# A change to a kernel

A Trainium2 kernel in raw Bass. Each change is traced through the code before it is run; then its result is given, and at the end why.

## The inputs

From the reference program:

~~~python
D_MODEL = 1024
BATCH = 1
SEQ = 256
DEPTH = 2
MIX_WIDTH = D_MODEL
HEAD_DIM = 64
ATTN_WIDTH = D_MODEL // 2
N_Q_HEADS = ATTN_WIDTH // HEAD_DIM
N_KV_HEADS = N_Q_HEADS // 4
KV_WIDTH = N_KV_HEADS * HEAD_DIM
WINDOW = 128
BLOCK = 128
ROPE_THETA = 500000.0
ROPE_DIM = HEAD_DIM // 4
CONV_WIDTH = D_MODEL // 4
CONV_K = 3
POOL_WIDTH = D_MODEL // 4
POOL_WINDOWS = (2, 4, 8, 16)
POOL_GROUP = POOL_WIDTH // len(POOL_WINDOWS)
IN_WIDTH = ATTN_WIDTH + 2 * KV_WIDTH + 3 * CONV_WIDTH + POOL_WIDTH
IN_SPLITS = (ATTN_WIDTH,
             ATTN_WIDTH + KV_WIDTH,
             ATTN_WIDTH + 2 * KV_WIDTH,
             ATTN_WIDTH + 2 * KV_WIDTH + CONV_WIDTH,
             ATTN_WIDTH + 2 * KV_WIDTH + 2 * CONV_WIDTH,
             ATTN_WIDTH + 2 * KV_WIDTH + 3 * CONV_WIDTH)
PEER_HEADS = 8
PEER_NKEYS = 128
PEER_EXPERTS = PEER_NKEYS * PEER_NKEYS
PEER_QDIM = 256
PEER_TOPK = 16
PEER_CHUNK = 128
EPS = 1e-6
MASK_VALUE = -1e30
N_A_LAYERS = DEPTH // 2
D_FF = 2816
def setup_inputs(seed=0):
    out = dict(first_inputs(seed))
    for name, value in second_inputs(seed + 1).items():
        if name != "x":
            out[name + "_2"] = value
    return out
def setup_inputs(seed=0):
    import zlib
    import numpy as np
    out = dict(_drawn_inputs(seed))
    spreads = {}
    factors = {'norm1_g': 2.974,
     'norm2_g': 22.135,
     'q_norm_g': 8.0,
     'k_norm_g': 8.0,
     'attn_sink': 8.0,
     'rg_b_a_2': 64.0,
     'rg_b_x_2': 53.217,
     'pool_scale': 3.328,
     'ffn1_pre_g_2': 7.647,
     'ffn1_post_g_2': 8.0,
     'mix_pre_g_2': 4.591,
     'mix_post_g_2': 5.218,
     'ffn2_pre_g_2': 7.686,
     'ffn2_post_g_2': 8.0,
     'rg_conv_b_2': 2.679,
     'kv_norm_g_2': 6.375}
    for name, (base, spread) in spreads.items():
        noise = np.random.default_rng([zlib.crc32(name.encode()), seed]).standard_normal(out[name].shape)
        drawn = base * np.exp(spread * noise) if base else spread * noise
        out[name] = __import__('jax').numpy.asarray(drawn.astype(out[name].dtype))
    for name, factor in factors.items():
        out[name] = (out[name] * factor).astype(out[name].dtype)
    return out
~~~

## The kernel

This version passes the check below. Parts that the changes do not touch are left out, as marked.

~~~python
from contextlib import ExitStack
import numpy as np
import concourse.bass as bass
from concourse import mybir
ALU = mybir.AluOpType
ACT = mybir.ActivationFunctionType
F32 = mybir.dt.float32
F32R = mybir.dt.float32r
I32 = mybir.dt.int32
U32 = mybir.dt.uint32
AX_X = mybir.AxisListType.X
P = 128
SEQ = 256
D = 1024
KC = D // P
TILES = SEQ // P
DEPTH = 2
# ... lines 18 to 20 left out
HEAD = 64
# ... lines 22 to 28 left out
PADDED = SEQ + 2 * PAD
ATTN_W = Q_HEADS * HEAD
KV_W = KV_HEADS * HEAD
# ... lines 32 to 46 left out
SUPER = 4
# ... lines 48 to 50 left out
SLOTS = 4
SLOT = 4096
N = 512
def program(nc, A, out):
    with ExitStack() as ctx:
# ... lines 56 to 76 left out
        c_act = sb("c_act", [P, KC])
# ... lines 78 to 91 left out
        bias_pad = sb("bias_pad", [P, D])
# ... lines 93 to 159 left out
        mod = c1(6 * D, "p (s d) -> p s d", s=6)
# ... lines 161 to 217 left out
        BLK = 256
# ... lines 219 to 221 left out
        SHIFT1, SCALE1, GATE1, SHIFT2, SCALE2, GATE2 = range(6)
        ADA_PAIR = 2 * D
        ADA_PAIRS = KC // 2
        def ada_piece(v):
            at = v // SLOTS * ADA_PAIR
            return ring[:, v % SLOTS, at:at + ADA_PAIR].rearrange("p (k n) -> p k n", n=D)
# ... lines 228 to 277 left out
        c_act_ready = sem("c_act_ready")
        ada_in = [sem(f"ada_in{u}") for u in range(SLOTS)]
        ada_free = [sem(f"ada_free{u}") for u in range(SLOTS)]
        bias_free = sem("bias_free")
        segment_ready = sem("segment_ready")
        spread_for_act, spread_for_dve = sem("spread_for_act"), sem("spread_for_dve")
# ... lines 284 to 290 left out
        bias_in = sem("bias_in")
# ... lines 292 to 333 left out
        gu_summed = sums_ready
        rnn_rows_in, rnn_cols_ready = sem("rnn_rows_in"), sem("rnn_cols_ready")
        rnn_zeroed, rnn_w_in = sem("rnn_zeroed"), sem("rnn_w_in")
        abs_ready, exp_ready, decay_ready = sem("abs_ready"), sem("exp_ready"), sem("decay_ready")
        rec_in_ready, rec_ready = sem("rec_in_ready"), sem("rec_ready")
# ... lines 339 to 344 stand in the diff
        c_summed, c_ready, c_back, neg_c_ready = sem("c_summed"), sem("c_ready"), sem("c_back"), sem("neg_c_ready")
        x_final = sem("x_final")
        out_stored = sem("out_stored")
        act_steps, dve_steps, pool_steps = sem("act_steps"), sem("dve_steps"), sem("pool_steps")
        def fan(eng, s):
            eng.drain().then_inc(s, 1)
        class Count:
            def __init__(self):
                self.value = 0
            def next(self):
                self.value += 1
                return self.value
# ... lines 357 to 359 left out
            def reset(self):
                value, self.value = self.value, 0
                assert value
                return value
# ... lines 364 to 382 left out
        def _(sp):
            sp.dma_start(c_cols[:], A["c"].rearrange("o (p k) -> p (o k)", k=KC)).then_inc(c_loaded, 16)
            sp.dma_start(pos_i[:], A["positions"].rearrange("o (t p) -> (o t) p", p=P)).then_inc(pos_loaded, 16)
            def load(n, parts, given=slot_in):
                sp.wait_ge(slot_free[n % SLOTS], 1)
                sp.sem_inc(slot_free[n % SLOTS], -1)
                for off, rows, k, m, src in parts:
                    sp.dma_start(ring[0:rows, n % SLOTS, off:off + k * m].rearrange("p (k m) -> p k m", k=k), src).then_inc(given[n % SLOTS], 16)
            def load_gain(l, name, gain, given, free):
# ... lines 392 to 399 stand in the diff
                bias_row(l, segment, bias_pad)
            def segment_piece(l, segment, q, v):
                src = A["w_ada"][l].rearrange("(p k) n -> p k n", k=KC)
                sp.dma_start(ada_piece(v), src[:, 2 * q:2 * q + 2, segment * D:(segment + 1) * D]).then_inc((plain_in + ada_in)[v], 16)
            def later_piece(l, segment, q):
                sp.wait_ge(ada_free[q], 1)
                sp.sem_inc(ada_free[q], -1)
                segment_piece(l, segment, q, SLOTS + q)
            segment_piece(0, SCALE1, 0, 0)
            sp.wait_ge(bias_free, 2)
            sp.sem_inc(bias_free, -2)
            bias_row(0, SCALE1, bias_pad)
            bias_row(0, SHIFT1, first_pad)
            for q in range(1, ADA_PAIRS):
                segment_piece(0, SCALE1, q, q)
            sp.dma_start(x[:], A["x"].rearrange("o (t p) d -> p (o t) d", p=P)).then_inc(x_loaded, 16)
            load_gain(0, "norm1_g", gain_pre, pre_in, pre_free)
            for q in range(ADA_PAIRS):
                segment_piece(0, SHIFT1, q, SLOTS + q)
            for l in range(DEPTH):
                def of(name):
                    return A[name][l]
# ... lines 422 to 428 left out
                sp.dma_start(mix_rows[0:6, :], A["conv_w"][l:l + 1].rearrange("o k (c p) -> (o k c) p", p=P)).then_inc(pe_params, 16)
                sp.dma_start(mix_rows[6:8, :], A["pool_scale"][l:l + 1].rearrange("o (c p) -> (o c) p", p=P)).then_inc(pe_params, 16)
                sp.dma_start(keys_raw[:], A["peer_keys"][l:l + 1].rearrange("o s k d -> k (o s) d")).then_inc(pe_params, 16)
                groups = A["pool_w"][l:l + 1].rearrange("o (c s) i e -> s i (o c) e", s=2)
                for s in range(2):
                    sp.dma_start(pool_w[HEAD * s:HEAD * s + HEAD, :, HEAD * s:HEAD * s + HEAD], groups[s]).then_inc(pe_params, 16)
                segment_bias(l, GATE1)
                for q in range(ADA_PAIRS):
                    later_piece(l, GATE1, q)
                load_gain(l, "norm2_g", gain_post, post_in, post_free)
                load_in(SLOTS)
                sp.dma_start(qk_gain[:, 0, :], A["q_norm_g"][l:l + 1].to_broadcast([P, HEAD])).then_inc(dve_params, 16)
                sp.dma_start(qk_gain[:, 1, :], A["k_norm_g"][l:l + 1].to_broadcast([P, HEAD])).then_inc(dve_params, 16)
                sp.dma_start(sink[:], A["attn_sink"][l:l + 1].to_broadcast([P, Q_HEADS])).then_inc(dve_params, 16)
                segment_bias(l, SCALE2)
                load_in(SLOTS + 1)
                later_piece(l, SCALE2, 0)
                load_in(SLOTS + 2)
                for q in range(1, ADA_PAIRS):
                    later_piece(l, SCALE2, q)
                w_out = of("w_out").rearrange("(k p) n -> p k n", p=P)
                for slot in (SLOTS - 1, *range(SLOTS - 1)):
                    u = OUT_BLOCKS[slot]
                    load(slot, [(0, P, 2, D, w_out[:, 2 * u:2 * u + 2, :])], plain_in)
# ... lines 453 to 461 stand in the diff
                def load_head(head):
                    slot, half = head_half(l, head)
                    src = w_q[:, :, head * BLK:(head + 1) * BLK]
                    free, given = (slot_free, plain_in) if half == 0 else (ada_free, ada_in)
                    sp.wait_ge(free[slot], 1)
                    sp.sem_inc(free[slot], -1)
                    sp.dma_start(head_weights(l, head), src).then_inc(given[slot], 16)
                load_head(0)
                if l + 1 < DEPTH:
                    segment_bias(l + 1, SCALE1)
                    for q in range(ADA_PAIRS):
                        later_piece(l + 1, SCALE1, q)
                for head in range(1, SLOTS):
                    load_head(head)
                if l + 1 < DEPTH:
                    segment_bias(l + 1, SHIFT1)
                    for q in range(ADA_PAIRS):
                        later_piece(l + 1, SHIFT1, q)
                for head in range(SLOTS, EXPERT_HEADS):
                    load_head(head)
            def gain(name, layer, pre):
                src = A[name][layer:layer + 1, :] if layer is not None else A[name].unsqueeze(0)
                sp.wait_ge(pre_free if pre else post_free, 1)
                sp.sem_inc(pre_free if pre else post_free, -1)
                sp.dma_start((gain_pre if pre else gain_post)[:], src.to_broadcast([P, D])).then_inc(pre_in if pre else post_in, 16)
            def feed_forward(f):
                name, layer = FF_NAMES[f]
                w_g = A[name + "_w_gate_2"][layer].rearrange("(k p) n -> p k n", p=P)
                w_u = A[name + "_w_up_2"][layer].rearrange("(k p) n -> p k n", p=P)
                w_d = A[name + "_w_down_2"][layer].rearrange("(j p) n -> p j n", p=P)
                gain(name + "_pre_g_2", layer, True)
                def chunk(n, j):
                    load(n, [(0, P, KC, P, w_g[:, :, bass.ds(j * P, P)]),
                             (KC * P, P, KC, P, w_u[:, :, bass.ds(j * P, P)]),
                             (2 * KC * P, P, 1, D, w_d[:, bass.ds(j, 1), :])])
# ... lines 497 to 505 left out
            for name, row, count in rows:
                src = A[name][0] if count > 1 else A[name]
                sp.dma_start(rnn_rows[row * R_CHUNKS:(row + count) * R_CHUNKS, :], src.rearrange("k (c p) -> (k c) p", p=RC)).then_inc(rnn_rows_in, 16)
            gain("mix_pre_g_2", 0, True)
            w = A["rg_w_in_2"][0].rearrange("(k p) n -> p k n", p=P)
# ... lines 511 to 514 left out
            w = A["rg_w_out_2"][0].rearrange("(c p) n -> p c n", p=RC)
            for u in range(R_CHUNKS):
                load(first["rnn_out"] + u, [(0, RC, 1, D, w[:, u:u + 1, :])])
            feed_forward(1)
            sp.dma_start(wf[:], A["w_fgate_2"].rearrange("(k p) n -> p k n", p=P)).then_inc(wf_ready, 16)
            sp.dma_start(bf[:], A["b_fgate_2"].unsqueeze(0)).then_inc(wf_ready, 16)
# ... lines 521 to 540 left out
        def _(pool):
            g = nc.gpsimd
            build = Count()
            g.memset(bias_pad[:], 0.0).then_inc(bias_free, 1)
            g.memset(first_pad, 0.0).then_inc(bias_free, 1)
# ... lines 546 to 586 left out
            pool.sem_inc(const_steps, -build.reset())
            pool.sem_inc(tables, 1)
            steps = Count()
            for l in range(DEPTH):
                pool.wait_ge(zc_ready, 1)
                pool.sem_inc(zc_ready, -1)
                g.tensor_tensor(conv_u[:], zc[:, 4:6, :], zc[:, 0:2, :], ALU.mult).then_inc(pool_steps, 1)
                pool.wait_ge(pool_steps, steps.next())
                for cc in range(2):
                    w = [mix_cols[:, 2 * k + cc:2 * k + cc + 1] for k in range(3)]
                    g.tensor_scalar(conv_o[:, cc, :], conv_u[:, cc, :], w[1], None, ALU.mult).then_inc(pool_steps, 1)
                    pool.wait_ge(pool_steps, steps.next())
                    g.tensor_scalar(conv_t[:, cc, 1:SEQ], conv_u[:, cc, 0:SEQ - 1], w[0], None, ALU.mult).then_inc(pool_steps, 1)
                    pool.wait_ge(pool_steps, steps.next())
                    g.tensor_tensor(conv_o[:, cc, 1:SEQ], conv_o[:, cc, 1:SEQ], conv_t[:, cc, 1:SEQ], ALU.add).then_inc(pool_steps, 1)
                    pool.wait_ge(pool_steps, steps.next())
                    g.tensor_scalar(conv_t[:, cc, 0:SEQ - 1], conv_u[:, cc, 1:SEQ], w[2], None, ALU.mult).then_inc(pool_steps, 1)
                    pool.wait_ge(pool_steps, steps.next())
                    g.tensor_tensor(conv_o[:, cc, 0:SEQ - 1], conv_o[:, cc, 0:SEQ - 1], conv_t[:, cc, 0:SEQ - 1], ALU.add).then_inc(pool_steps, 1)
                    pool.wait_ge(pool_steps, steps.next())
                g.tensor_tensor(mixT[:, 4:6, :], conv_o[:], zc[:, 2:4, :], ALU.mult).then_inc(pool_steps, 1)
                pool.wait_ge(pool_steps, steps.next())
                pool.sem_inc(conv_ready, 1)
                g.memset(pool_in[:], 0.0).then_inc(pool_steps, 1)
                pool.wait_ge(pool_steps, steps.next())
                g.tensor_copy(pool_in[:, :, PAD:PAD + SEQ], zc[:, 6:8, :]).then_inc(pool_steps, 1)
                pool.wait_ge(pool_steps, steps.next())
                src, lo, hi = pool_in, 0, PADDED
                for n, w in enumerate(WINDOWS):
# ... lines 616 to 618 left out
                    g.tensor_tensor(dst[:, :, lo:hi], src[:, :, lo - left:hi - left], src[:, :, lo + right:hi + right], ALU.add).then_inc(pool_steps, 1)
                    pool.wait_ge(pool_steps, steps.next())
                    src = dst
                    rows, cc = slice(HEAD * (n % 2), HEAD * (n % 2) + HEAD), n // 2
                    g.tensor_tensor(pooled[rows, cc, :], src[rows, cc, PAD:PAD + SEQ], window_share[rows, cc, :], ALU.mult).then_inc(pool_steps, 1)
# ... lines 624 to 629 stand in the diff
                    pool.wait_ge(u_free, 1)
                    pool.sem_inc(u_free, -1)
                    g.indirect_dma_start(u_place(l, k), None, A["peer_u"],
                                         bass.IndirectOffsetOnAxis(chosen_by[p][:, k:k + 1], 0)).then_inc(u_in[k], 16)
                def v_row(p, k):
                    pool.wait_ge(v_free, 1)
                    pool.sem_inc(v_free, -1)
                    g.indirect_dma_start(v_place(l, k), None, A["peer_v"],
# ... lines 638 to 709 left out
            g.memset(w_gates[0], 0.0).then_inc(pool_steps, 1)
            pool.wait_ge(pool_steps, steps.next())
            g.memset(w_gates[1], 0.0).then_inc(pool_steps, 1)
            pool.wait_ge(pool_steps, steps.next())
            g.memset(rec_in[:, :, 0:CONV_K - 1], 0.0).then_inc(pool_steps, 1)
            pool.wait_ge(pool_steps, steps.next())
            pool.sem_inc(rnn_zeroed, 1)
            for which, name in enumerate(("rg_w_a_2", "rg_w_x_2")):
                src = A[name][0].rearrange("(s b) i d -> b i s d", b=SUPER)
                for b in range(SUPER):
                    lo = b * LRU
                    while lo < (b + 1) * LRU:
                        hi = min((b + 1) * LRU, (lo // RC + 1) * RC)
                        pool.dma_start(w_gates[which][lo % RC:lo % RC + hi - lo, :, lo // RC, b * LRU:(b + 1) * LRU],
                                       src[b, lo - b * LRU:hi - b * LRU]).then_inc(rnn_w_in, 16)
                        lo = hi
            pool.sem_inc(pool_steps, -steps.reset())
# ... lines 727 to 733 left out
        def _(act):
# ... lines 735 to 740 left out
            a.activation(c_act[:], c_cols[:], ACT.Silu).then_inc(c_act_ready, 1)
            def mean_square(source, t, give, squares=junk):
                a.activation(squares, source, ACT.Square, accum_out=mean_sq[:, t:t + 1]).then_inc(act_steps, 1)
                act.wait_ge(act_steps, steps.next())
                a.activation(rms[:, t:t + 1], mean_sq[:, t:t + 1], ACT.Sqrt, bias=eps[:], scale=1.0 / D).then_inc(give, 1)
# ... lines 746 to 749 left out
            def norm_x():
                for t in range(TILES):
                    norm_x_tile(t)
                act.sem_inc(act_steps, -steps.reset())
            def acc_rows(t):
                return ps[:, 2 * t:2 * t + 2, :].rearrange("p b n -> p (b n)")
            def norm_acc(last):
# ... lines 757 to 764 left out
                act.sem_inc(act_steps, -steps.reset())
            def evacuate_hT_tile(t, target, banks):
                for half in range(2):
                    act.wait_ge(hT_turned, 1)
                    act.sem_inc(hT_turned, -1)
                    a.activation(target[:, 4 * half:4 * half + 4, t * P:(t + 1) * P],
                                 ps[:, banks + 2 * t + half, :].rearrange("p (k t) -> p k t", t=P), ACT.Copy).then_inc(hT_ready, 1)
# ... lines 772 to 774 left out
            def high(n, hi, width, dmas=1):
# ... lines 776 to 778 left out
                a.activation(hi[slot][:, 0:width], ring[:, slot, 0:width], ACT.Copy).then_inc(w_hi_ready, 1)
            def bank(j):
                return WORK + j % 4
            def softmax_exps():
                a.activation(table_use[:], eps[:], ACT.Exp).then_inc(act_steps, 1)
                act.wait_ge(act_steps, steps.next())
                for u, (t, heads) in enumerate(attention_units(True)):
# ... lines 786 to 794 left out
                    for half in range(2):
                        act.wait_ge(p_turned, 1)
                        act.sem_inc(p_turned, -1)
                        a.activation(pT2[:, 4 * half:4 * half + 4, :], ps[:, half, :].rearrange("p (i t) -> p i t", t=P),
                                     ACT.Copy).then_inc(pT_ready, 1)
            act.sem_inc(x_ready, TILES)
            def spread(target, bank):
                act.wait_ge(spread_for_act, 1)
                act.sem_inc(spread_for_act, -1)
                a.activation(target, ps[:, bank:bank + 2, :].rearrange("p b n -> p (b n)"), ACT.Copy).then_inc(mod_ready, 1)
            for l in range(DEPTH):
# ... lines 806 to 815 left out
                act.sem_inc(act_steps, -steps.reset())
# ... lines 817 to 827 left out
                def evacuate_qk():
# ... lines 829 to 834 left out
                    for t in range(TILES):
                        act.wait_ge(qk_turned, 1)
                        act.sem_inc(qk_turned, -1)
                        for g in range(KV_HEADS):
                            rows = slice(HEAD * g, HEAD * g + HEAD)
                            a.activation(qTz[rows, GROUP * g:GROUP * g + GROUP, t * P:(t + 1) * P],
                                         ps[rows, 1 + t, :].rearrange("p (c t) -> p c t", t=P), ACT.Copy, scale=HEAD ** -0.5).then_inc(qkT_ready, 1)
                for b in range(IN_BLOCKS):
                    for t in range(2):
# ... lines 844 to 849 left out
                        if b < 2:
                            dst = qk[:, t, 0:Q_HEADS, :].rearrange("p (c g) d -> p g c d", g=KV_HEADS)[:, b]
                            src = ps[:, bank(job), 0:BLK].rearrange("p (c d) -> p c d", d=HEAD)
                        elif b == 2:
                            a.activation(qk[:, t, Q_HEADS:QK, :].rearrange("p h d -> p (h d)"), ps[:, bank(job), 0:KV_W], ACT.Copy)
                            dst, src = v_tok[:, t, :], ps[:, bank(job), KV_W:2 * KV_W]
                        else:
                            dst, src = zc[:, 2 * (b - 3) + t, :], ps[:, bank(job), 0:SEQ]
                        a.activation(dst, src, ACT.Copy).then_inc(job_taken, 1)
# ... lines 859 to 863 left out
                    if b == 4:
                        act.wait_ge(params_turned, 1)
                        act.sem_inc(params_turned, -1)
                        a.activation(mix_cols[:], ps[:, 3, 2 * KEYS:2 * KEYS + 8], ACT.Copy)
                        a.activation(keysT[:].rearrange("p s k -> p (s k)"), ps[:, 3, 0:2 * KEYS], ACT.Copy)
                    if b == 3:
                        act.wait_ge(head_sq_ready, 1)
                        act.sem_inc(head_sq_ready, -1)
                        a.activation(head_rms[:], head_sq[:], ACT.Sqrt, bias=eps[:], scale=1.0 / HEAD).then_inc(head_rms_ready, 1)
# ... lines 873 to 875 left out
                spread(mod[:, GATE1, :], 0)
# ... lines 877 to 885 left out
                def evacuate_pT():
                    for half in range(2):
                        act.wait_ge(p_turned, 1)
                        act.sem_inc(p_turned, -1)
                        a.activation(pT[:, 4 * half:4 * half + 4, :], ps[:, half, :].rearrange("p (i t) -> p i t", t=P),
                                     ACT.Copy).then_inc(pT_ready, 1)
# ... lines 892 to 896 left out
                a.activation(mixT[:, 0:4, 0:P], ps[:, 0, :].rearrange("p (c t) -> p c t", t=P), ACT.Copy).then_inc(mixT_ready, 1)
                act.wait_ge(pool_done, 1)
                act.sem_inc(pool_done, -1)
                for cc in range(2):
                    a.activation(mixT[:, 6 + cc, :], ps[:, 1, cc * SEQ:(cc + 1) * SEQ], ACT.Copy, scale=mix_cols[:, 6 + cc:7 + cc])
                act.wait_ge(attn_turned, 1)
                act.sem_inc(attn_turned, -1)
                a.activation(mixT[:, 0:4, P:SEQ], ps[:, 2, :].rearrange("p (c t) -> p c t", t=P), ACT.Copy).then_inc(mixT_ready, 1)
                a.activation(table_use[:], eps[:], ACT.Sqrt).then_inc(act_steps, 1)
                act.wait_ge(act_steps, steps.next())
                spread(mod[:, SHIFT2, :], 2)
                norm_x_tile(0)
                evacuate_hT_tile(0, hT, WORK)
                norm_x_tile(1)
                act.sem_inc(act_steps, -steps.reset())
                def first_head(t):
                    for c in range(2):
# ... lines 914 to 918 left out
                        a.activation(qpT[:, 0, c, t * P:(t + 1) * P], ps[:, 2 * t, half], ACT.Copy).then_inc(job_taken, 1)
# ... lines 920 to 922 left out
                        a.activation(key_s[:, t * EXPERT_HEADS, c, :], ps[:, 2 * t + 1, half], ACT.Copy).then_inc(job_taken, 1)
# ... lines 924 to 926 left out
                spread(mod[:, GATE2, :], 2)
# ... lines 928 to 930 left out
                def query(head):
                    nonlocal job
                    for c in range(2):
# ... lines 934 to 937 left out
                        a.activation(qpT[:, head % 2, c, :], ps[:, job % 4, 0:SEQ], ACT.Copy).then_inc(job_taken, 1)
                        job += 1
                    fan(act, queries_ready)
                def key_products(head):
# ... lines 942 to 944 left out
                    a.activation(key_s.rearrange("p (t n) h k -> p t n (h k)", t=TILES)[:, :, head, :],
                                 ps[:, job % 4, :].rearrange("p (t k) -> p t k", t=TILES),
                                 ACT.Copy).then_inc(job_taken, 1)
# ... lines 948 to 960 left out
                a.activation(h_rows(0), h[:, 0, :], ACT.Copy).then_inc(h_beside, 1)
# ... lines 962 to 975 left out
                a.activation(h_rows(1), h[:, 1, :], ACT.Copy).then_inc(h_beside, 1)
# ... lines 977 to 985 left out
                act.sem_inc(act_steps, -steps.reset())
# ... lines 987 to 996 left out
                else:
                    act.sem_inc(act_steps, -steps.reset())
            def high_ff(n):
                high(n, w_hi_slots, FF_SLOT, 3)
            def high_third(n, third):
# ... lines 1002 to 1006 left out
                a.activation(w_hi[:, slot, part], ring[:, slot, part], ACT.Copy).then_inc(w_hi_ready, 1)
            def high_block(n):
                high(n, w_hi_slots, KC * BLK)
            def high_rnn(n):
# ... lines 1011 to 1014 left out
                a.activation(rnn_hi[0:rows, slot, 0:width], ring[0:rows, slot, 0:width], ACT.Copy).then_inc(w_hi_ready, 1)
            def feed_forward(f, ahead, beside=None):
# ... lines 1017 to 1031 left out
                if f != 2:
                    norm_x_tile(1)
                    act.sem_inc(act_steps, -steps.reset())
# ... lines 1035 to 1058 left out
            a.activation(rnn_cols[:].rearrange("p k c -> p (k c)"), ps[0:RC, 0, 0:8 * R_CHUNKS], ACT.Copy).then_inc(rnn_cols_ready, 1)
            act.wait_ge(abs_ready, 1)
            act.sem_inc(abs_ready, -1)
            a.activation(decay[:, 1, :], decay[:, 0, :], ACT.Exp, scale=-1.0).then_inc(exp_ready, 1)
            job = 0
            def evacuate(j, dst, function, gate_half=False):
# ... lines 1065 to 1070 left out
                a.activation(dst, ps[0:RC, bank(job), 0:SEQ], function).then_inc(job_taken, 1)
# ... lines 1072 to 1080 left out
            def gates(s):
                nonlocal job
                for dst, row in ((gate_r, 5), (gate_i, 6)):
                    for j in range(3 * s, 3 * s + 3):
                        act.wait_ge(job_done, 1)
                        act.sem_inc(job_done, -1)
                        a.activation(dst[:, j, :], ps[0:RC, bank(job), 0:SEQ], ACT.Sigmoid, bias=rnn_cols[:, row, j:j + 1]).then_inc(job_taken, 1)
# ... lines 1088 to 1096 left out
                ins.then_inc(gates_ready, 1)
            def roots(s):
                act.wait_ge(root_in, 1)
                act.sem_inc(root_in, -1)
                part = gate_r[:, 3 * s:3 * s + 3, :]
                a.activation(part, part, ACT.Sqrt).then_inc(root_ready, 1)
# ... lines 1103 to 1123 left out
            for lo, hi in ((0, 3), (3, 6), (6, 8)):
                ins = a.activation(gate_g[:, lo:hi, :], gate_g[:, lo:hi, :], ACT.Gelu_apprx_tanh)
                if hi % 3 == 0:
                    ins.then_inc(gelu_ready, 1)
# ... lines 1128 to 1133 left out
            act.sem_inc(act_steps, -steps.reset())
            norm_acc(first["rnn_out"] + R_CHUNKS - 1)
            def high_kv(n):
                high_block(n)
                if n == first["kv"] + 1:
                    act.wait_ge(wf_ready, 32)
                    a.activation(wf_hi[:], wf[:], ACT.Copy).then_inc(w_hi_ready, 1)
# ... lines 1141 to 1144 left out
            for j in range(16):
                if j == 2:
                    act.wait_ge(job_done, 1)
                    act.sem_inc(job_done, -1)
                    a.activation(f_heads, ps[0:HEADS2, bank(0), 0:SEQ], ACT.Copy).then_inc(f_by_head, 1)
                    act.wait_ge(f_turned, 1)
                    act.sem_inc(f_turned, -1)
                    a.activation(f_tok[:], ps[:, bank(0), 0:TILES * HEADS2], ACT.Copy).then_inc(f_ready, 1)
# ... lines 1153 to 1159 left out
                a.activation(dst, ps[:, j if j < 2 else bank(j + 3), 0:BLK], ACT.Copy).then_inc(job_taken, 1)
                if j == 2:
                    act.wait_ge(abs_ready, 1)
                    act.sem_inc(abs_ready, -1)
                    a.activation(logs[:, 1, :], logs[:, 0, :], ACT.Exp, scale=-1.0).then_inc(exp_ready, 1)
# ... lines 1165 to 1179 left out
            def keep_neg_c():
# ... lines 1181 to 1184 left out
                a.activation(neg_c[:], ps[:, 1, 0:SEQ], ACT.Copy).then_inc(neg_c_ready, 1)
# ... lines 1186 to 1211 left out
        def _(pe):
# ... lines 1213 to 1217 left out
            def bank(j):
# ... lines 1219 to 1288 left out
            def channel_job(j, w, col, low, passes=three_passes):
# ... lines 1290 to 1292 left out
                passes(ps[:, bank(j), 0:SEQ], [(w[0][:, k, cols], w[1][:, k, cols], hT_hi[:, k, :], low[:, k, :])
                                               for k in range(KC)]).then_inc(job_done, 1)
            def token_job(j, w, width, t, low):
# ... lines 1296 to 1298 left out
                three_passes(ps[:, bank(j), 0:width], [(hT_hi[:, k, tokens], low[:, k, tokens], w[0][:, k, :], w[1][:, k, :])
                                                       for k in range(KC)]).then_inc(job_done, 1)
            BOTH = (0, 1)
            def accumulate_rows(parts, start, stop, places=((0, BOTH), (1, BOTH)), banks=0):
                for t, halves in places:
                    for i, (source, w) in enumerate(parts):
                        for c in halves:
                            ins = mm(ps[:, banks + 2 * t + c, :], source[:, t * P:(t + 1) * P], w[:, c * N:(c + 1) * N],
# ... lines 1307 to 1310 left out
            def attend():
# ... lines 1312 to 1325 left out
                for u, (t, heads) in enumerate(units):
# ... lines 1327 to 1329 left out
                    for half in range(2):
                        for i in range(2 * half, 2 * half + 2):
                            for k in range(TILES):
                                src = min(k, chunks - 1)
                                ins = nc.tensor.transpose(ps[:, half, ((2 * i + k) % 4) * P:((2 * i + k) % 4 + 1) * P],
                                                          scores2[:, u % 2, i, src * P:(src + 1) * P], ident[:])
# ... lines 1336 to 1344 left out
                        for k in range(chunks):
                            values = v2[:, k, head * HEAD:(head + 1) * HEAD]
                            ins = mm(ps[:, 2 + u % 2, i * HEAD:(i + 1) * HEAD], pT2[:, 2 * i + k, :], values,
                                     start=(k == 0), stop=(k == chunks - 1))
# ... lines 1349 to 1357 stand in the diff
            spread(mod[:, GATE1, :], 0, spread_for_dve)
            pe.wait_ge(c_act_ready, 1)
            for q in (0, 2):
                pe.wait_ge(ada_in[q], 16)
                pe.sem_inc(ada_in[q], -16)
                for k in range(2):
                    for c in range(2):
                        ins = mm(ps[:, 2 + c, :], c_act[:, 2 * q + k:2 * q + k + 1].to_broadcast([P, P]),
                                 ada_piece(SLOTS + q)[:, k, c * N:(c + 1) * N], start=(q == 0 and k == 0), stop=False)
                ins.then_inc(ada_free[q], 1)
            spread(gain_post, 2, spread_for_act, False)
            for l in range(DEPTH):
# ... lines 1370 to 1494 left out
                spread(mod[:, SCALE2, :], 0, spread_for_dve)
                out_rows(2, 0, stop=True)
                out_rows(1, 1).then_inc(slot_free[1], 1)
                spread(mod[:, SHIFT2, :], 2, spread_for_act)
                out_rows(2, 1).then_inc(slot_free[2], 1)
                out_rows(3, 1, stop=True)
                def weights_in(head):
                    slot, half = head_half(l, head)
                    given = plain_in[slot] if half == 0 else ada_in[slot]
                    pe.wait_ge(given, 16)
                    pe.sem_inc(given, -16)
# ... lines 1506 to 1521 left out
                        mm(ps[:, 2 * t + 1, c * KEYS:(c + 1) * KEYS], qpT[:, 0, c, tokens], keysT[:, c, :],
                           start=True, stop=True).then_inc(job_done, 1)
                turn_h_tile(0, WORK)
                pe.wait_ge(spread_taken, 1)
# ... lines 1526 to 1536 stand in the diff
                    w = weights_in(head)
                    for c in range(2):
                        pe.wait_ge(job_taken, 1)
                        pe.sem_inc(job_taken, -1)
# ... lines 1541 to 1544 left out
                def key_products(head):
# ... lines 1546 to 1549 left out
                    pe.sem_inc(job_taken, -1)
                    for t in range(TILES):
                        for c in range(2):
                            ins = mm(ps[:, job % 4, (2 * t + c) * KEYS:(2 * t + c + 1) * KEYS],
                                     qpT[:, head % 2, c, t * P:(t + 1) * P], keysT[:, c, :], start=True, stop=True)
# ... lines 1555 to 1560 stand in the diff
                    if l + 1 < DEPTH and head == 3:
                        pe.wait_ge(spread_taken, 1)
                        pe.sem_inc(spread_taken, -1)
                        spread(gain_post, 6, spread_for_act)
                key_products(EXPERT_HEADS - 1)
# ... lines 1566 to 1691 left out
            for u in range(R_CHUNKS):
                if u % 3 == 0:
                    pe.wait_ge(rnn_out_ready, 1)
                    pe.sem_inc(rnn_out_ready, -1)
# ... lines 1696 to 1807 left out
        def _(dve):
# ... lines 1809 to 1880 left out
            def pre_norm():
# ... lines 1882 to 1887 left out
                dve.sem_inc(dve_steps, -steps.reset())
# ... lines 1889 to 1910 left out
            def first_close(u):
# ... lines 1912 to 1915 left out
                v.tensor_tensor(row_sum[:, u, :], row_sum[:, u, :], sink_e[:, u, :], ALU.add).then_inc(dve_steps, 1)
# ... lines 1917 to 1924 left out
            def softmax_rows():
# ... lines 1926 to 1960 left out
                dve.sem_inc(dve_steps, -steps.reset())
            def segment_part(q, place, target, free, begin):
                piece = ada_piece(place)
                given = (plain_in + ada_in)[place]
                dve.wait_ge(given, 16)
                dve.sem_inc(given, -16)
# ... lines 1967 to 1972 left out
                if q == ADA_PAIRS - 1:
                    dve.sem_inc(segment_ready, 1)
            def later_part(q, target, free=ada_free):
                if q == 0:
                    dve.wait_ge(bias_in, 16)
                    dve.sem_inc(bias_in, -16)
                segment_part(q, SLOTS + q, target, free, bias_pad[:] if q == 0 else None)
                if q == 0:
                    dve.sem_inc(bias_free, 1)
            def scaled_gain(target, bank, gain):
                dve.wait_ge(spread_for_dve, 1)
                dve.sem_inc(spread_for_dve, -1)
                v.scalar_tensor_tensor(target, ps[:, bank:bank + 2, :].rearrange("p b n -> p (b n)"), 1.0, gain, ALU.add, ALU.mult).then_inc(dve_steps, 1)
# ... lines 1986 to 1999 left out
            def rope_angles():
# ... lines 2001 to 2011 left out
                v.tensor_scalar(angle[:, 1], angle[:, 1], near, None, ALU.add).then_inc(dve_steps, 1)
# ... lines 2013 to 2015 left out
                for part in (part1, part2, part3):
                    v.scalar_tensor_tensor(angle[:, 0], angle[:, 1], -part, angle[:, 0], ALU.mult, ALU.add).then_inc(dve_steps, 1)
# ... lines 2018 to 2020 left out
                v.tensor_scalar(angle[:, 3], angle[:, 2], float(np.pi / 2), None, ALU.add).then_inc(dve_steps, 1)
# ... lines 2022 to 2024 left out
                v.scalar_tensor_tensor(angle[:, 3], angle[:, 1], -two_pi, angle[:, 3], ALU.mult, ALU.add).then_inc(dve_steps, 1)
                dve.wait_ge(dve_steps, steps.next())
                v.tensor_scalar(angle[:, 3], angle[:, 3], pi, -pi, ALU.min, ALU.max).then_inc(angle_ready, 1)
            dve.wait_ge(c_act_ready, 1)
            dve.wait_ge(bias_in, 32)
            dve.sem_inc(bias_in, -32)
            for q in range(ADA_PAIRS):
                segment_part(q, q, mod[:, GATE1, :], slot_free, bias_pad[:] if q == 0 else None)
            dve.sem_inc(bias_free, 1)
# ... lines 2034 to 2046 left out
            for l in range(DEPTH):
                v.tensor_scalar(expert_base[:], expert_base[:], float(EXPERTS), None, ALU.add).then_inc(dve_steps, 1)
# ... lines 2049 to 2061 left out
                later_part(0, mod[:, GATE1, :])
                low_in(3)
                later_part(1, mod[:, GATE1, :])
                low_in(4)
                later_part(2, mod[:, GATE1, :])
# ... lines 2067 to 2073 left out
                v.tensor_reduce(head_sq[:], qk_sq[:], AX_X, ALU.add).then_inc(head_sq_ready, 1)
                later_part(3, mod[:, GATE1, :])
# ... lines 2076 to 2095 left out
                v.tensor_tensor(second_half, rope_t[:, 2], rope_t[:, 3], ALU.add).then_inc(qk_done, 1)
                parts = [(q, segment) for segment in (SCALE2, SHIFT2) for q in range(ADA_PAIRS)]
                def next_part():
                    q, segment = parts.pop(0)
                    later_part(q, mod[:, segment, :])
# ... lines 2101 to 2109 left out
                next_part()
                first_close(2)
                next_part()
                first_close(3)
                dve.sem_inc(dve_steps, -steps.reset())
# ... lines 2115 to 2129 stand in the diff
                    for _ in range(min(count, len(first_parts))):
                        q, k, segment = first_parts.pop(0)
                        target = mod[:, 0, :] if segment == SCALE1 else gain_post[:]
                        if k == 0:
                            dve.wait_ge(ada_in[q], 16)
                            dve.sem_inc(ada_in[q], -16)
                        if q == 0 and k == 0:
                            dve.wait_ge(bias_in, 16)
                            dve.sem_inc(bias_in, -16)
                        before = bias_pad[:] if q == 0 and k == 0 else target
                        v.scalar_tensor_tensor(target, ada_piece(SLOTS + q)[:, k, :], c_act[:, 2 * q + k:2 * q + k + 1], before,
                                               ALU.mult, ALU.add).then_inc(dve_steps, 1)
                        dve.wait_ge(dve_steps, steps.next())
                        if k == 1:
                            dve.sem_inc(ada_free[q], 1)
                            if q == 0:
                                dve.sem_inc(bias_free, 1)
                            if q == ADA_PAIRS - 1:
                                dve.sem_inc(segment_ready, 1)
                for t in range(TILES):
                    dve.wait_ge(rows_done, 1)
                    dve.sem_inc(rows_done, -1)
                    if t == TILES - 1:
                        dve.sem_inc(slot_free[SLOTS - 1], 1)
                    add_gated(t, GATE1, h_rows)
                    next_first(1)
# ... lines 2156 to 2161 stand in the diff
                    v.max_index(numbers[:, s, 0:8], best[:, s, 0:8], scored[:, s, :]).then_inc(dve_steps, 1)
                    dve.wait_ge(dve_steps, steps.next())
                    v.match_replace(half_r[:, s, :], best[:, s, 0:8], scored[:, s, :], LEAST).then_inc(dve_steps, 1)
                    dve.wait_ge(dve_steps, steps.next())
# ... lines 2166 to 2169 left out
                def best_pairs(p, target=None):
                    v.tensor_tensor(cand[:].rearrange("p (i j) -> p i j", i=TOPK), best[:, 0, :].unsqueeze(2).to_broadcast([P, TOPK, TOPK]),
                                    best[:, 1, :].unsqueeze(1).to_broadcast([P, TOPK, TOPK]), ALU.add).then_inc(dve_steps, 1)
# ... lines 2173 to 2195 left out
                    v.tensor_reduce(chosen[:], onehot[:], AX_X, ALU.add).then_inc(dve_steps, 1)
                    dve.wait_ge(dve_steps, steps.next())
                    v.scalar_tensor_tensor(expert_f[:], chosen[:, 0, :], float(KEYS), chosen[:, 1, :], ALU.mult, ALU.add).then_inc(dve_steps, 1)
                    dve.wait_ge(dve_steps, steps.next())
                    v.tensor_scalar(target if target is not None else expert[:, p, :], expert_f[:], expert_base[:], None, ALU.add).then_inc(expert_ready, 1)
# ... lines 2201 to 2206 left out
                    dve.wait_ge(key_s_ready, 1)
                    dve.sem_inc(key_s_ready, -1)
                for s in range(2):
                    head_scored()
# ... lines 2211 to 2223 stand in the diff
                    for j in rows:
                        row = u_place(l, g * GRP + j)
                        dve.wait_ge(u_in[g * GRP + j], (n + (l * UNITS + 1)) * 16)
                        ins = v.tensor_tensor_reduce(out=row, in0=row, in1=h_rows(t), scale=1.0, scalar=0.0,
                                                     op0=ALU.mult, op1=ALU.add, accum_out=dots[:, g, j:j + 1])
# ... lines 2229 to 2242 left out
                def diagonals(g, given=range(TOPK)):
# ... lines 2244 to 2247 left out
                    for j in range(GRP):
                        k = g * GRP + j
                        if k not in given:
                            continue
                        v.tensor_scalar(diag[:, k, :], ident[:], acts[:, g, j:j + 1], gate[:, k:k + 1], ALU.mult, ALU.mult).then_inc(diag_ready, 1)
                def half_unit(t, n, p, g, given=range(TOPK)):
# ... lines 2254 to 2256 left out
                    diagonals(g, given)
                def unit(t, n, p, scored):
# ... lines 2259 to 2264 left out
                    dve.sem_inc(dve_steps, -steps.reset())
# ... lines 2266 to 2278 left out
                dve.sem_inc(dve_steps, -steps.reset())
# ... lines 2280 to 2302 left out
                dve.sem_inc(dve_steps, -steps.reset())
# ... lines 2304 to 2308 left out
                dve.sem_inc(dve_steps, -steps.reset())
# ... lines 2310 to 2314 left out
                for k in BESIDE:
# ... lines 2316 to 2324 left out
                    if k == 14:
# ... lines 2326 to 2330 left out
                        v.tensor_tensor(beside, acc_rows(1), beside, ALU.add).then_inc(dve_steps, 1)
# ... lines 2332 to 2334 left out
                v.tensor_tensor(beside, beside, mod[:, GATE2, :], ALU.mult).then_inc(dve_steps, 1)
                dve.wait_ge(dve_steps, steps.next())
                v.tensor_tensor(x[:, 1, :], x[:, 1, :], beside, ALU.add).then_inc(x_ready, 1)
# ... lines 2338 to 2340 left out
                dve.sem_inc(dve_steps, -steps.reset())
# ... lines 2342 to 2351 left out
            def feed_forward(f, ahead, give=x_ready, beside=None):
                n0 = first[f"ff{f}"]
                def gated(b, last=False):
                    if not last:
# ... lines 2356 to 2358 left out
                        v.tensor_reduce(gu_sum, banks, AX_X, ALU.add).then_inc(gu_summed, 1)
# ... lines 2360 to 2367 left out
                if f == 0:
# ... lines 2369 to 2373 left out
                    dve.sem_inc(dve_steps, -steps.reset())
# ... lines 2375 to 2389 left out
                with dve.Fori(0, (FF_CHUNKS - 2) // SLOTS) as i:
# ... lines 2391 to 2393 left out
                    dve.sem_inc(dve_steps, -steps.reset())
# ... lines 2395 to 2398 left out
                dve.sem_inc(dve_steps, -steps.reset())
                add_normed(0.5, give)
            def log1p_series(t, total):
                v.tensor_scalar(t[2], t[1], 2.0, None, ALU.add).then_inc(dve_steps, 1)
# ... lines 2403 to 2411 left out
                for n in range(total - 1, 0, -1):
                    v.scalar_tensor_tensor(t[5], t[5], 1.0 / (2 * n + 1), t[4], ALU.add, ALU.mult).then_inc(dve_steps, 1)
                    dve.wait_ge(dve_steps, steps.next())
                v.scalar_tensor_tensor(t[5], t[5], 1.0, t[3], ALU.add, ALU.mult).then_inc(dve_steps, 1)
# ... lines 2416 to 2435 left out
            v.scalar_tensor_tensor(decay[:, 0, :], lam, -1.0, lam, ALU.mult, ALU.max).then_inc(abs_ready, 1)
            dve.wait_ge(exp_ready, 1)
            dve.sem_inc(exp_ready, -1)
# ... lines 2439 to 2441 left out
            v.tensor_tensor(decay[:, 0, :], decay[:, 0, :], decay[:, 5, :], ALU.add).then_inc(dve_steps, 1)
# ... lines 2443 to 2599 left out
~~~

## The check

Each version is built for the chip and then run in the instruction-level simulator with its race detector on. The run must end, and the outputs must be finite and agree with the reference within bounds. A version can fail by a data race, a semaphore race, a deadlock, NaN or inf, wrong values, a read of memory that it has not written, or a refusal by the build. The simulator fills memory that was never written with NaN and refuses most reads of bytes that still belong to an earlier tile.

## Change 1, to the kernel above

~~~diff
--- before.py
+++ after.py
@@ -339,6 +339,8 @@
         gates_ready, root_in, root_ready = sem("gates_ready"), sem("root_in"), sem("root_ready")
         gelu_ready, rnn_out_ready = sem("gelu_ready"), sem("rnn_out_ready")
         wf_ready = sem("wf_ready")
+        gate2_in = [gates_ready, root_in, root_ready, gelu_ready]
+        gate2_bias_in, gate2_ready = rnn_out_ready, abs_ready
         zeroed_for_act = sem("zeroed_for_act")
         f_by_head, f_turned = qk_done, qk_turned
         f_ready, log_f_ready = sem("f_ready"), sem("log_f_ready")
@@ -392,8 +394,8 @@
                 sp.wait_ge(free, 1)
                 sp.sem_inc(free, -1)
                 sp.dma_start(gain[:], A[name][l:l + 1].to_broadcast([P, D])).then_inc(given, 16)
-            def bias_row(l, segment, pad):
-                sp.dma_start(pad[0:1, :], A["b_ada"][l:l + 1, segment * D:(segment + 1) * D]).then_inc(bias_in, 16)
+            def bias_row(l, segment, pad, given=bias_in):
+                sp.dma_start(pad[0:1, :], A["b_ada"][l:l + 1, segment * D:(segment + 1) * D]).then_inc(given, 16)
             def segment_bias(l, segment):
                 sp.wait_ge(bias_free, 1)
                 sp.sem_inc(bias_free, -1)
@@ -453,9 +455,14 @@
                 segment_bias(l, SHIFT2)
                 for u in range(4):
                     later_piece(l, SHIFT2, u)
-                segment_bias(l, GATE2)
+                sp.wait_ge(bias_free, 1)
+                sp.sem_inc(bias_free, -1)
+                bias_row(l, GATE2, bias_pad, gate2_bias_in)
                 for q in range(ADA_PAIRS):
-                    later_piece(l, GATE2, q)
+                    sp.wait_ge(ada_free[q], 1)
+                    sp.sem_inc(ada_free[q], -1)
+                    src = A["w_ada"][l].rearrange("(p k) n -> p k n", k=KC)
+                    sp.dma_start(ada_piece(SLOTS + q), src[:, 2 * q:2 * q + 2, GATE2 * D:(GATE2 + 1) * D]).then_inc(gate2_in[q], 16)
                 w_q = of("peer_wq").rearrange("(k p) n -> p k n", p=P)
                 if l + 1 < DEPTH:
                     load_gain(l + 1, "norm1_g", gain_pre, pre_in, pre_free)
@@ -624,6 +631,23 @@
                     pool.wait_ge(pool_steps, steps.next())
                 pool.sem_inc(pool_steps, -steps.reset())
                 g.tensor_tensor(pooled[:], pooled[:], zc[:, 6:8, :], ALU.subtract).then_inc(pooled_ready, 1)
+                gate2 = mod[:, GATE2, :]
+                pool.wait_ge(c_act_ready, 1)
+                pool.wait_ge(gate2_bias_in, 16)
+                pool.sem_inc(gate2_bias_in, -16)
+                for q in range(ADA_PAIRS):
+                    piece = ada_piece(SLOTS + q)
+                    pool.wait_ge(gate2_in[q], 16)
+                    pool.sem_inc(gate2_in[q], -16)
+                    for k in range(2):
+                        g.scalar_tensor_tensor(gate2, piece[:, k, :], c_act[:, 2 * q + k:2 * q + k + 1],
+                                               bias_pad[:] if q == 0 and k == 0 else gate2, ALU.mult, ALU.add).then_inc(pool_steps, 1)
+                        pool.wait_ge(pool_steps, steps.next())
+                    pool.sem_inc(ada_free[q], 1)
+                    if q == 0:
+                        pool.sem_inc(bias_free, 1)
+                pool.sem_inc(gate2_ready, 1)
+                pool.sem_inc(pool_steps, -steps.reset())
                 chosen_by = [expert[:, 0, :], expert[:, 1, :], first_expert]
                 FIRST = 2
                 def u_row(p, k):
@@ -1349,9 +1373,9 @@
                     ins.then_inc(pv_done, 1)
                 pe.wait_ge(attn_done, 2)
                 pe.sem_inc(attn_done, -2)
-            def spread(source, bank, give, alone=True):
-                pe.wait_ge(segment_ready, 1)
-                pe.sem_inc(segment_ready, -1)
+            def spread(source, bank, give, alone=True, ready=segment_ready):
+                pe.wait_ge(ready, 1)
+                pe.sem_inc(ready, -1)
                 for c in range(2):
                     ins = mm(ps[:, bank + c, :], ones[:], source[:, c * N:(c + 1) * N], start=alone, stop=True)
                 ins.then_inc(give, 1)
@@ -1526,11 +1550,9 @@
                 pe.sem_inc(spread_taken, -1)
                 w_first = weights_in(0)
                 first_head(0, w_first)
-                spread(mod[:, GATE2, :], 2, spread_for_act)
+                spread(mod[:, GATE2, :], 2, spread_for_act, ready=gate2_ready)
                 turn_h_tile(1, WORK)
                 first_head(1, w_first)
-                if l + 1 < DEPTH:
-                    spread(mod[:, 0, :], 6, spread_for_dve)
                 job = 4
                 def query(head):
                     nonlocal job
@@ -1555,6 +1577,8 @@
                     ins.then_inc(job_done, 1)
                     job += 1
                 query(1)
+                if l + 1 < DEPTH:
+                    spread(mod[:, 0, :], 6, spread_for_dve)
                 for head in range(2, EXPERT_HEADS):
                     query(head)
                     key_products(head - 1)
@@ -2115,15 +2139,12 @@
                 while parts:
                     next_part()
                 more = l + 1 < DEPTH
-                later_part(0, mod[:, GATE2, :])
                 dve.wait_ge(post_in, 16)
                 dve.sem_inc(post_in, -16)
                 scaled_gain(mod[:, SCALE2, :], 0, gain_post[:])
                 dve.sem_inc(spread_taken, 1)
                 if l + 1 == DEPTH:
                     dve.sem_inc(post_free, 1)
-                for q in range(1, ADA_PAIRS):
-                    later_part(q, mod[:, GATE2, :])
                 take_mod()
                 first_parts = [(q, k, segment) for segment in (SCALE1, SHIFT1) for q in range(ADA_PAIRS) for k in range(2)] if more else []
                 def next_first(count):
@@ -2156,6 +2177,8 @@
                     if t == 0:
                         take_mod()
                     normalise_tile(t, mod[:, SCALE2, :], mod[:, SHIFT2, :])
+                    if t == 0:
+                        next_first(3)
                 def best_keys(s, scored=half_s):
                     v.max(best[:, s, 0:8], scored[:, s, :]).then_inc(dve_steps, 1)
                     dve.wait_ge(dve_steps, steps.next())
@@ -2211,13 +2234,14 @@
                     best_keys(s, key_s[:, 0])
                 best_pairs(0, first_expert[:])
                 if more:
-                    next_first(6)
+                    next_first(3)
+                    next_first(4)
                     dve.wait_ge(pre_in, 16)
                     dve.sem_inc(pre_in, -16)
                     scaled_gain(gain_pre[:], 6, gain_pre[:])
                     dve.sem_inc(spread_taken, 1)
                     dve.sem_inc(u_free, 1)
-                    next_first(8)
+                    next_first(4)
                     assert not first_parts
                 dve.sem_inc(dve_steps, -steps.reset())
                 def dot_rows(t, n, g, rows):
~~~

### Trace

Step 1. The hunks, in order.
- 1: `gate2_in` names `gates_ready, root_in, root_ready, gelu_ready`; `gate2_bias_in` is `rnn_out_ready`; `gate2_ready` is `abs_ready`.
- 2: `bias_row` gains `given`.
- 3: SP sends the GATE2 bias and its four pieces on those semaphores, behind the same `bias_free` and `ada_free[q]` waits.
- 4: Pool builds GATE2 in `mod[:, 5, :]` from ring halves 1 (elements 2048 to 4095 of slots 0..3), `c_act` and `bias_pad`.
- 5: `spread` gains `ready`.
- 6 and 7: the GATE2 spread waits `gate2_ready`; the spread of `mod[:, 0, :]` into banks 6 and 7 moves behind `query(1)`.
- 8: DVE loses four GATE2 parts.
- 9 and 10: `next_first` counts become 1, 3, 1, then 3, 4, a scaled gain, 4.

Step 2. Do the borrowed semaphores return to 0 before their old users? Per layer each `gate2_in[q]` goes 0, 16, 0 (`pool.sem_inc(gate2_in[q], -16)`), as does the bias one. `gate2_ready` goes 0, 1, 0, with PE taking it. SP's layer 1 increment on `gate2_in[q]` needs `ada_free[q]`, and Pool returns that after its -16. The old users (`.then_inc(abs_ready, 1)` on decay, `gates_ready`, `root_in`, `rnn_out_ready`) stand in the second half, behind both layers. Layer 1's GATE2 spread, and with it every Pool decrement, lies before the product `beside * mod[:, GATE2, :]` that makes the final x. No increment of one use can meet the other use's wait.

Step 3. Shared free counters. `ada_free[q]`: DVE's SHIFT2 part gives 1, SP takes it for GATE2, Pool gives 1, and SP takes it for `later_piece(l + 1, SCALE1, q)` or for a head in half 1. There is never more than one outstanding grant. `bias_free` follows the same chain: DVE after SHIFT2 q=0, Pool after GATE2 q=0, DVE after SCALE1 q=0. Pool gives it only after `pool.wait_ge(pool_steps, steps.next())`, so `bias_pad` has been read. SP cannot take a wrong grant.

Step 4. The data of each Pool step. There are eight instructions: q=0,k=0 reads `bias_pad`, the other seven read `gate2` back. Each carries `pool_steps` +1 and is waited for. The Trainium skill's GPSIMD page warns that successive Pool instructions do not synchronise the cores; here every one has a completion wait, and each core also stays on its own partitions. `steps.reset()` ran just before, so the waits are 1..8, then -8, and the assertion sees 8. The preceding `pooled` subtract carries only `pooled_ready`; it writes `pooled`, which no GATE2 step names. `c_act` is guarded by `pool.wait_ge(c_act_ready, 1)`; the printed PE and DVE waits on it do not decrement, so layer 1 passes it also.

Step 5. Operand legality. All operands are fp32 in SBUF, shapes [128,1024], with a [128,1] scalar, and every start partition is 0. No PSUM is named. `g.tensor_scalar` already takes [P,1] scalars on this engine. The Trainium skill does not say outright that GpSimd takes `scalar_tensor_tensor`; no printed line refuses it. This stays a residual doubt.

Step 6. Who else touches `mod[:, GATE2, :]` while Pool writes it earlier than DVE did? In layer 0 the prologue target is `mod[:, GATE1, :]`. In layer 1 the last earlier reader is DVE's `v.tensor_tensor(beside, beside, mod[:, GATE2, :], ALU.mult)`, which precedes `x_ready`. Pool reaches the block only after `zc_ready` of layer 1, and `zc` covers all 256 tokens, so both x tiles were finished. The closing write is ACT's spread, which needs PE's matmuls, which need `gate2_ready`. Whether another name overlays that segment of the c1 area stands in lines left out.

Step 7. Can Pool's wait for the pieces stop the machine? Pool waits on SP's GATE2 pieces; these wait on SHIFT2 parts by DVE and on the w_out loads. Of Pool's signals in the same layer, those DVE parts and the attention need `pooled_ready` and `conv_ready` at most, both given before the new block. Pool's gathers come after it and are first needed for the experts. No cycle appears.

Step 8. DVE's removals. The four parts took `ada_in[q]`, `bias_in` and gave `segment_ready`; SP no longer sends the first two, and PE no longer takes the third for GATE2. `segment_ready` in layer 0 from SCALE2: SCALE2, SHIFT2, SCALE1, SHIFT1, and the PE takes are SCALE2, SHIFT2, `mod[:, 0, :]`, `gain_post`. Balanced and in order.

Step 9. The `next_first` counts. There are 2*4*2 = 16 parts. Tile 0 does 1 then 3, tile 1 does 1, total 5; then 3 makes 8, finishing SCALE1 and raising `segment_ready`; 4 makes 12; the last 4 makes 16, so `assert not first_parts` holds. SHIFT1's `segment_ready` comes only at 16, after the scaled gain.
The three at tile 0 need SCALE1 piece 1. SP sends it right behind piece 0, which the old `next_first(1)` already needed at this tile, and its `ada_free[1]` now comes from Pool. It does not depend on tile 1.

Step 10. Does `next_first(4)` before `scaled_gain(gain_pre[:], 6, ...)` block? It needs SHIFT1 bias and pieces 0 and 1. The bias grant came at SCALE1 q=0. SP first does `load_head` 1..3; slot 3 was released by DVE at tile 1 and `out_rows` releases 1 and 2. PE waits for the `spread_taken` of this scaled gain only at head 3, and before this change PE also stood at head 3 until all SHIFT1 parts were in, so these loads cannot need PE past that point. `u_free` is given later, but no SP line shown waits on it. The target `gain_post` was last read by SCALE2's scaled gain on DVE, in a completed step.

Step 11. The moved PE spread. DVE's eighth part follows `best_pairs(0, first_expert[:])`, needing `key_s_ready` from tile work; in PE's own order the moved spread stands behind `first_head(1)`. `query(1)` needs `weights_in(1)`, and SP loads head 1 after SCALE1 pieces, whose `ada_free` grants are Pool's. So `query(1)` does not wait for the spread.
Banks: `query(1)` runs jobs 4 and 5 in banks 0 and 1, with `job_taken` waits. The spread uses 6 and 7, last holding tile 1's transposes, read by ACT before `first_head(1)` could consume hT. Layer 1 always ran `query(1)` directly, so no guard from the old spread position was needed for banks 0 and 1. The second spread into bank 6 waits `spread_taken`, given after DVE's read.

Step 12. Could `mod_ready` be met by the wrong spread? SHIFT2's take precedes normalise of tile 0, and PE spreads GATE2 after `first_head(0)`, which needs that tile. The order still holds.

Step 13. Values: the sum keeps the same order of operands, parts and fp32 arithmetic, so only the engine differs.

Step 14. Weighing. No fault was met. The riskiest access is Pool's early write of `mod[:, GATE2, :]`, closed against the previous layer by `pool.wait_ge(zc_ready, 1)` and towards PE by `pe.wait_ge(ready, 1)` on `gate2_ready`. What remains is the acceptance of the instruction on GpSimd and a hidden overlay of that segment. The forecast is that the check passes.

Verdict before the run: it passes the check (chance of passing: 80 in 100).

### Result

The version was refused by the build.

~~~text
ValueError: I-1030: Engine Pool is invalid for TensorScalarPtr instruction. Must be DVE. A scalar_tensor_tensor runs only on the Vector engine (DVE), and the compiler refuses the program. Use nc.vector.scalar_tensor_tensor
  line 2622, in kernel: program(nc, views, out)
  line 547, in program: @block.gpsimd
  line 643, in _: g.scalar_tensor_tensor(gate2, piece[:, k, :], c_act[:, 2 * q + k:2 * q + k + 1],
~~~

## Trying a fix

I-1030 says that Pool cannot run a scalar_tensor_tensor, which needs DVE. Message line 643 is the change's `g.scalar_tensor_tensor(gate2, ...)`, inside the function that line 547 marks `@block.gpsimd`; line 2622 calls `program`. Step 5 left this as a doubt. The build met the call at l=0, q=0, k=0; the same line would emit all 16 over two layers. No other printed Pool line uses it. The repair can multiply and add on Pool with forms it already uses, `g.tensor_scalar` and `g.tensor_tensor`. The product needs 1024 fp32 per partition: `piece[:, k, :]` serves, since only Pool uses it between `gate2_in[q]` and `ada_free[q]`. Moving the work back to DVE would undo the change.

~~~diff
--- before.py
+++ after.py
@@ -641,6 +641,7 @@
                     pool.sem_inc(gate2_in[q], -16)
                     for k in range(2):
-                        g.scalar_tensor_tensor(gate2, piece[:, k, :], c_act[:, 2 * q + k:2 * q + k + 1],
-                                               bias_pad[:] if q == 0 and k == 0 else gate2, ALU.mult, ALU.add).then_inc(pool_steps, 1)
+                        g.tensor_scalar(piece[:, k, :], piece[:, k, :], c_act[:, 2 * q + k:2 * q + k + 1], None, ALU.mult).then_inc(pool_steps, 1)
+                        pool.wait_ge(pool_steps, steps.next())
+                        g.tensor_tensor(gate2, piece[:, k, :], bias_pad[:] if q == 0 and k == 0 else gate2, ALU.add).then_inc(pool_steps, 1)
                         pool.wait_ge(pool_steps, steps.next())
                     pool.sem_inc(ada_free[q], 1)
~~~

Both replacement forms already stand in Pool's convolution code. Each layer now has 16 counted steps, each awaited, and the reset takes 16 away. Product and sum keep their order, and SP refills a piece only after its last sum. The in-place write to the ring is new but lies inside the slot's grant. The main remaining risk is a fault in the moved spread, the early GATE2 write or the borrowed semaphores, which the refusal would have hidden. Chance of passing: 80 in 100.

The patched version passed the check.

The run confirms that the build accepts `g.tensor_scalar` and `g.tensor_tensor` here and that the whole version passes; it was not run on a chip. No run tested the other hunks alone. The patch cures the fault: GATE2 stays on Pool. It gives up the fused step, for 16 counted Pool steps a layer instead of 8, and each piece's raw weights. Running the fused step on DVE would also meet the engine rule, but would hand that work back to DVE.

## Why change 1 failed

The rule that decides the case comes from the message: a fused `scalar_tensor_tensor` is an instruction of the Vector engine, whatever its operands are. No semaphore, slot or value takes part. Before the change the printed GATE2 parts went through `later_part` on DVE, and every printed use of the fused form was issued as `v.`, so no printed line broke the rule.

On a chip. The build refuses this version, so no program exists and nothing reaches a chip.

The trace in hindsight. Step 5 met the fault and let it go: "This stays a residual doubt." It argued from `g.tensor_scalar`, a different instruction with one tensor input, and so took a legal scalar operand as support for the fused form.

The printed code gave a warning. Every `scalar_tensor_tensor` printed before the change is issued as `v.`, including the same piece-times-`c_act` step for SCALE1 and SHIFT1 in `next_first`. The body of `segment_part`, which did the GATE2 work, is partly left out. Printed Pool arithmetic uses only `tensor_tensor` and `tensor_scalar`, and its tap sums take a multiply and then a separate add. That pattern suggests the restriction but does not prove it; the engine rule proves it.

Step 14 named this acceptance among what remained, yet called the write of `mod[:, GATE2, :]` the riskiest access. The counts recheck: 8 Pool steps a layer in the failing version, 16 in the patched version, and 1 + 3 + 1 + 3 + 4 + 4 = 16 parts for `next_first`.

To carry over. When a change moves an instruction from Vector to Pool, check that exact instruction against what Pool may run before tracing its semaphores. A fused `scalar_tensor_tensor` is refused there even with all operands fp32 in SBUF, and a legal `tensor_scalar` or `tensor_tensor` on Pool does not vouch for it.
